# A change to a kernel

A Trainium2 kernel in raw Bass. Each change is traced through the code before it is run; then its result is given, and at the end why.

## The inputs

From the reference program:

~~~python
D_MODEL = 1024
BATCH = 1
SEQ = 256
DEPTH = 2
CHUNK = 64
PLE_DIM = 256
EPS = 1e-6
NEG_INF = -1e30
RET_HEADS = 4
RET_QK_DIM = 64
RET_V_DIM = 128
RET_ROPE_THETA = 10000.0
CA_HEADS = 8
CA_HEAD_DIM = 64
CA_BACK_CHUNKS = 8
CA_MAX_REL = 128
SW_Q_HEADS = 16
SW_KV_HEADS = 2
SW_HEAD_DIM = 64
SW_WINDOW = 128
SW_BACK_CHUNKS = SW_WINDOW // CHUNK - 1
ROPE_THETA = 500000.0
ROPE_DIM = SW_HEAD_DIM // 4
MOE_GROUPS = 4
MOE_EXPERTS_PER_GROUP = 4
MOE_TOP_K = 2
MOE_D_FF = 512
N_EVEN = (DEPTH + 1) // 2
N_ODD = DEPTH // 2
EVEN_IN_WIDTH = 2 * RET_HEADS * RET_QK_DIM + 2 * RET_HEADS * RET_V_DIM + 3 * CA_HEADS * CA_HEAD_DIM
EVEN_MIX_WIDTH = RET_HEADS * RET_V_DIM + CA_HEADS * CA_HEAD_DIM
ODD_IN_WIDTH = (SW_Q_HEADS + 2 * SW_KV_HEADS) * SW_HEAD_DIM
ODD_MIX_WIDTH = SW_Q_HEADS * SW_HEAD_DIM
kernel_name = "hybrid_streaming_retention_chunkattn_swa_hmoe"
~~~

The reference program's inputs, by name, type and shape:

~~~text
x: float32 [1, 256, 1024]
p: float32 [2, 1, 256, 256]
norm_mix: float32 [2, 1024]
norm_ffn: float32 [2, 1024]
norm_ple: float32 [2, 1024]
final_norm: float32 [1024]
even_w_in: float32 [1, 1024, 3072]
even_ret_gn: float32 [1, 512]
even_rel_bias: float32 [1, 8, 257]
even_w_out: float32 [1, 1024, 1024]
odd_w_qkv: float32 [1, 1024, 1280]
odd_b_qkv: float32 [1, 1280]
odd_sinks: float32 [1, 16]
odd_w_out: float32 [1, 1024, 1024]
odd_b_out: float32 [1, 1024]
moe_w_group: float32 [2, 1024, 4]
moe_b_group: float32 [2, 4]
moe_w_router: float32 [2, 1024, 4, 4]
moe_b_router: float32 [2, 4, 4]
moe_w_gate: float32 [2, 4, 4, 1024, 512]
moe_w_up: float32 [2, 4, 4, 1024, 512]
moe_w_down: float32 [2, 4, 4, 512, 1024]
ple_w_proj: float32 [2, 256, 1024]
ple_w_gate: float32 [2, 1024, 1024]
~~~

## The kernel

This version passes the check below. Parts that the changes do not touch are left out, as marked.

~~~python
from contextlib import ExitStack
import numpy as np
import concourse.bass as bass
from concourse import mybir
F32 = mybir.dt.float32
F32R = mybir.dt.float32r
I32 = mybir.dt.int32
ALU = mybir.AluOpType
ACT = mybir.ActivationFunctionType
AX = mybir.AxisListType
P = 128
D = 1024
KD = D // P
SEQ = 256
TT = SEQ // P
# ... lines 16 to 26 left out
NE = G * E
# ... lines 28 to 31 left out
SLOTS = 2 * SEQ
# ... lines 33 to 47 left out
    slot, before, landed, second = {}, {}, {}, {}
# ... lines 49 to 61 left out
    for l, (u0, after, slots) in enumerate(((U_MOE0, U_HALVES0, BETWEEN_SLOTS), (U_MOE1, U_HALVES1, END_SLOTS))):
# ... lines 63 to 81 left out
        half = dim // 2
# ... lines 83 to 122 left out
def build(nc, x, p, norm_mix, norm_ffn, norm_ple, final_norm, even_w_in, even_ret_gn, even_rel_bias, even_w_out,
# ... lines 124 to 128 left out
    with ExitStack() as ctx:
# ... lines 130 to 132 left out
        def sem(name):
            if name not in named:
                named[name] = ctx.enter_context(nc.semaphore(name))
            return named[name]
        W = sb("weights", [P, NSLOT, UN])
        H = sb("residual", [P, TT, D])
        XB = sb("normalised", [P, 2 * TT * D])
        C = sb("constants", [P, C_N])
        NW = sb("norm_weights", [P, 6, KD])
        GN = sb("ret_gn", [P, 4])
        WR = sb("router_weights", [P, 2, KD, 20])
# ... lines 144 to 148 left out
        RT = sb("router_temps", [P, 480])
# ... lines 150 to 152 left out
        with nc.sbuf_tensor("rows_split", [P, 2, TT, D], F32R) as HL:
# ... lines 154 to 162 left out
        XE = sb("expert_rows", [P, 2, KD, BLK])
# ... lines 164 to 170 left out
        LASTSQ, FIRSTSQ = RT[:, 0:1], RT[:, 1:2]
        SM = RT[:, 80:144].rearrange("p (n h) -> p n h", n=4)
        ES = RT[:, 144:176].rearrange("p (t h) -> p t h", t=TT)
        B = [ctx.enter_context(nc.psum_tensor(f"bank{n}", [P, 512], F32)) for n in range(8)]
        XT = XB[:, TT * D:2 * TT * D].rearrange("p (k s) -> p k s", k=KD)
# ... lines 176 to 200 left out
        BNS = RT[:, 0:48].rearrange("p (t h n) -> p t h n", t=TT, h=RH)
        BNA = RT[:, 48:64].rearrange("p (t h n) -> p t h n", t=TT, h=RH)
        BNE = RT[:, 64:72]
        BNR = RT[:, 72:80]
        HR0 = RT[:, 180:182]
# ... lines 206 to 218 left out
        XS = XB[:, 0:KD * SLOTS].rearrange("p (k s) -> p k s", k=KD)
# ... lines 220 to 222 left out
        HSP = [HL[:, part] for part in range(2)]
# ... lines 224 to 229 left out
        def rstd(kn, t):
            return ST[:, kn, 4 + t:5 + t]
# ... lines 232 to 266 left out
        def _(sp):
# ... lines 268 to 276 left out
            def cols(n, w, a, width=512):
                put(n, unit(n)[:, 0:KD * width].rearrange("p (k n) -> p k n", k=KD),
                    w[:, a:a + width].rearrange("(p k) n -> p k n", p=P))
            def rows(n, w, a):
                put(n, unit(n).rearrange("p (k n) -> p k n", k=KD), w[:, a:a + 512].rearrange("(k p) n -> p k n", p=P))
            def paired_rows(n, w, a):
                reusable(n)
                for g in range(SKV):
                    sp.dma_start(unit(n)[64 * g:64 * g + 64, :].rearrange("p (k n) -> p k n", k=KD),
                                 w[512 * g:512 * g + 512, a:a + 512].rearrange("(k p) n -> p k n", p=64))\
                        .then_inc(landed(n)[0], 16)
            def load(srcs, e, m, dst, done):
                s = srcs[m][e]
                if m < 2:
                    sp.dma_start(dst, s.rearrange("(p k) f -> p (k f)", p=P)).then_inc(done, 16)
                else:
                    sp.dma_start(dst.rearrange("p (j n) -> p j n", j=2), s.rearrange("(j p c) d -> p j (c d)", j=2, c=2))\
                        .then_inc(done, 16)
            def experts(l, u0):
                srcs = (wg_d, wu_d, wd_d)
                def load_half(e, m, n, half, done):
# ... lines 298 to 302 left out
                    sp.dma_start(dst, src).then_inc(done, 16)
                def half_reusable(n, half):
# ... lines 305 to 310 left out
                    else:
                        l0, e0, m0 = before[0]
                        done = ("y_halves", "y_ready") if m0 == 2 else ("gate_up_halves", "gate_up_ready")
                        sp.wait_ge(sem(done[half]), NE * l0 + e0 + 1)
# ... lines 315 to 352 left out
            sp.dma_start(H[:, 0, :], x[0, 0:P, :]).then_inc(sem("x0_landed"), 16)
            order = [0, 512, 1536, 2048, 2560, 1024]
            for half in range(2):
                sp.dma_start(unit(U_IN).rearrange("p (k n) -> p k n", k=KD)[:, 4 * half:4 * half + 4, :],
                             even_w_in[0][:, order[0]:order[0] + 512].rearrange("(p k) n -> p k n", p=P)
                             [:, 4 * half:4 * half + 4, :]).then_inc((landed(U_IN)[0], sem("first_unit_rest"))[half], 16)
            sp.dma_start(H[:, 1, :], x[0, P:SEQ, :]).then_inc(sem("x1_landed"), 16)
            sp.dma_start(C[:, P:], const[:, P:]).then_inc(sem("const_landed"), 16)
            cols(U_IN + 1, even_w_in[0], order[1])
# ... lines 362 to 365 left out
            for u in range(2, 6):
                cols(U_IN + u, even_w_in[0], order[u])
# ... lines 368 to 370 left out
            def ple(l, gate, halves):
                put(halves, unit(halves)[:, 0:2 * D].rearrange("p (k n) -> p k n", k=2),
                    ple_w_proj[l].rearrange("(k p) n -> p k n", p=P))
                for c in range(2):
                    cols(gate + c, ple_w_gate[l], 512 * c)
            ple(0, U_GATE0, U_HALVES0)
            sp.dma_start(unit(U_HALVES0)[:, 2 * D:4 * D].rearrange("p (k n) -> p k n", k=KD),
                         odd_w_qkv[0][:, 1024:1280].rearrange("(p k) n -> p k n", p=P)).then_inc(sem("qkv_rest_landed"), 16)
            cols(U_QKV, odd_w_qkv[0], 0)
            cols(U_QKV + 1, odd_w_qkv[0], 512)
# ... lines 381 to 392 left out
        def _(pool):
            pool.memset(HALF[:, :], -0.5).then_inc(sem("half_set"), 1)
            def power(kn):
                for t in range(TT):
                    pool.wait_ge(sem("ms_ready"), 2 * kn + t + 1)
                    pool.tensor_tensor(rstd(kn, t), ST[:, kn, 2 + t:3 + t], HALF[:, 0:1], ALU.pow)\
                        .then_inc(sem("rstd_ready"), 1)
            pool.dma_start(NW[:, 0, :], norm_mix[0].rearrange("(p k) -> p k", p=P)).then_inc(sem("first_norm_landed"), 16)
# ... lines 401 to 403 left out
            for n, w in enumerate((norm_mix, norm_ffn, norm_ple)):
                for l in range(2):
                    if n + l > 0:
                        pool.dma_start(NW[:, 3 * l + n, :], w[l].rearrange("(p k) -> p k", p=P)).then_inc(small, 16)
# ... lines 408 to 417 left out
            def experts(l):
# ... lines 419 to 421 left out
                pool.wait_ge(sem("rows_ready"), 8 * (l + 1))
# ... lines 423 to 442 left out
            for t in range(TT):
                pool.wait_ge(sem("hT_ready"), 2 * (2 * 3 + t) + 2)
                pool.wait_ge(sem("squares_ready"), 2 * 3 + t + 1)
                pool.tensor_tensor(H[:, t, :], H[:, t, :], BO, ALU.add).then_inc(sem("bo_added"), 1)
# ... lines 447 to 451 left out
        def _(pe):
            def transposes(kn, t, banks):
                if kn == 0:
                    pe.wait_ge(sem(f"x{t}_landed"), 16)
                else:
                    pe.wait_ge(sem("h_updates"), h_done(kn - 1, t))
                for half in range(2):
                    for kk in range(4):
                        mm = pe.transpose(B[banks[half]][:, tok(kk)], H[:, t, 4 * half + kk:D:KD], ident)
                    mm.then_inc(sem("hT_ready"), 1)
# ... lines 462 to 464 left out
            def project_part(n, t, bank, half, done, width=512, first=0):
                if half == 0:
                    s, v = landed(n)
                    pe.wait_ge(s, v)
                elif n == U_IN:
                    pe.wait_ge(sem("first_unit_rest"), 16)
                w = unit(n)[:, first:first + KD * width].rearrange("p (k n) -> p k n", k=KD)
                for k in range(4 * half, 4 * half + 4):
                    mm = pe.matmul(B[bank][:, 0:width], XT[:, k, tok(t)], w[:, k, :], start=(k == 0), stop=(k == KD - 1))
                if half == 1:
                    mm.then_inc(sem(done), 1)
            def project_rows(n, t, bank, done, width=512, first=0):
                for half in range(2):
                    project_part(n, t, bank, half, done, width, first)
            def in_unit(u, t):
                if u >= 2:
                    pe.wait_ge(sem("in_by_dve" if t == 0 else "in_by_act"), u - 1)
                project_rows(U_IN + u, t, 2 * (u % 2) + t, "in_ready")
# ... lines 483 to 591 left out
            pe.wait_ge(sem("in_by_act"), 5)
            probs0(0)
            scores0(2)
            probs0(1)
            scores0(3)
            in_unit(5, 1)
            values0(0)
            values0(1)
            pe.wait_ge(sem("ret_out"), 1)
            turn_rows(RET, 0, 1, "ret_turned")
            probs0(2)
            scores0(4)
            probs0(3)
            scores0(5)
            pe.wait_ge(sem("att0_out"), 1)
            turn_rows(MIXA, 0, 0, "mix0_turned")
            values0(2)
            values0(3)
            mixed0(0)
            project_rows(U_OUT0, 0, 0, "out0_ready")
            probs0(4)
            probs0(5)
            values0(4)
            values0(5)
            project_rows(U_OUT0 + 1, 0, 1, "out0_ready")
            pe.wait_ge(sem("ret_out"), 2)
            turn_rows(RET, 1, 3, "ret_turned")
            pe.wait_ge(sem("att0_out"), 2)
            turn_rows(MIXA, 1, 2, "mix0_turned")
            mixed0(1)
            def experts(l, u0):
                kn, out, done = 3 * l + 1, (U_OUT0, U_OUT1)[l], f"out{l}_ready"
                def logits(t, half):
                    pe.wait_ge(sem("xT_by_act" if half else "xT_by_dve"), 2 * kn + t + 1)
                    for k in range(4 * half, 4 * half + 4):
                        mm = pe.matmul(B[0][:, t * 20:(t + 1) * 20], XT[:, k, tok(t)], WR[:, l, k, :],
                                       start=(k == 0), stop=(k == KD - 1))
                    return mm
                def unread(n):
                    for _ in range(n):
# ... lines 632 to 644 stand in the diff
                pe.wait_ge(sem("chosen"), l + 1)
                M = RT[:, 100:132].rearrange("p (t e) -> p t e", t=TT)
                low, one = C[:, C_LOW:C_LOW + P], C[:, C_ONE:C_ONE + P]
                pe.matmul(B[2][:, 0:NE], one, M[:, 0, :], start=True, stop=False)
                pe.matmul(B[2][:, 0:NE], one, M[:, 1, :], start=False, stop=True).then_inc(sem("counts_ready"), 1)
# ... lines 650 to 660 stand in the diff
                                           stop=(t + part == TT))
                        if t == 1:
                            mm.then_inc(sem("rows_ready"), 1)
                def spread():
                    pe.wait_ge(sem("gates_ready"), l + 1)
                    pe.wait_ge(sem("rows_by_act"), 4 * (l + 1))
                    pe.wait_ge(sem("rows_by_dve"), 4 * (l + 1))
                    for c in range(4):
                        pe.matmul(B[6][:, tok(c)], RT[:, 404 + c:405 + c].to_broadcast([P, P]), ident, start=True, stop=True)
                    for c in range(4):
                        mm = pe.matmul(B[7][:, tok(c)], RT[:, 86 + c:87 + c].to_broadcast([P, P]), ident, start=True, stop=True)
                    mm.then_inc(sem("srow_ready"), 1)
                def gate_up(bank, rows, slots, second, halves, parts=(0, 1)):
                    for k in range(4 * parts[0], 4 * parts[-1] + 4):
                        if k == KD // 2:
                            second()
                        for j in range(2):
                            a = k * FF + j * (FF // 2)
                            mm = pe.matmul(bank[j * BLK:(j + 1) * BLK, :].rearrange("p (m f) -> p m f", m=2), rows[:, k, :],
                                           W[:, slots, a:a + FF // 2], start=(k == 0), stop=(k == KD - 1))
                        if k == KD // 2 - 1 and halves is not None:
                            mm.then_inc(halves, 1)
                    return mm
                def turned_back():
                    for c in range(2):
                        mm = pe.transpose(B[6][:, c * P:(c + 1) * P], US[:, c:2 * P:2], ident)
                    return mm
                def down(bank, hid, wd, second, halves):
                    for f in range(KF):
                        if f == KF // 2:
                            second()
                        for half in range(2):
                            mm = pe.matmul(bank[half * BLK:(half + 1) * BLK, :], hid[:, 2 * (f % 2) + f // 2, :],
                                           wd[:, f, half * 512:(half + 1) * 512], start=(f == 0), stop=(f == KF - 1))
                        if f == KF // 2 - 1 and halves is not None:
                            mm.then_inc(halves, 1)
                    return mm
                def scatter(par, start, t, stop=False, ready=None):
                    for part in range(2):
                        if ready is not None:
# ... lines 701 to 814 left out
            def ple(l, gate, halves):
# ... lines 816 to 832 left out
                project_rows(gate, 0, gate_bank(0, 0), "pg_ready")
                project_rows(gate + 1, 0, gate_bank(0, 1), "pg_ready")
                p_product(1)
                xt_ready(kn, 1)
                project_rows(gate, 1, gate_bank(1, 0), "pg_ready")
                if l == 0:
                    transposes(3, 0, (pp_bank(0, 0), pp_bank(0, 1)))
                if l == 0:
                    project_rows(gate + 1, 1, gate_bank(1, 1), "pg_ready")
                else:
                    s, v = landed(gate + 1)
                    pe.wait_ge(s, v)
                    w = unit(gate + 1).rearrange("p (k n) -> p k n", k=KD)
                    for c, bank in enumerate((gate_bank(1, 1), 5)):
                        if c == 1:
                            pe.wait_ge(sem("pg_tanh"), 6)
                        for k in range(KD):
                            mm = pe.matmul(B[bank][:, 0:256], XT[:, k, tok(1)], w[:, k, 256 * c:256 * c + 256],
                                           start=(k == 0), stop=(k == KD - 1))
# ... lines 852 to 888 left out
            def values1(n):
                t, g, heads = odd_group(n)
                pe.wait_ge(sem("pt1_copied"), n + 1)
                half, cols = slice(64 * g, 64 * g + 64), slice(P + 64 * g, P + 64 * g + 64)
                if t == 0:
                    pe.wait_ge(sem("qkv_added"), 4)
                    pe.wait_ge(sem("k1T_copied"), 2)
                    mm = pe.matmul(B[heads[0] % 2][half, :], KV[:, 0, cols], PT1[n % 2], start=True, stop=True)
                else:
# ... lines 898 to 900 left out
                    mm = pe.matmul(dst[:, :, 64:P], KV[:, 1, cols], prob[:, :, 64:P], start=True, stop=True)
# ... lines 902 to 905 left out
            def project_kv(t):
                pe.wait_ge(sem("qkv_rest_landed"), 16)
                project_rows(U_HALVES0, t, t, "qkv_ready", width=256, first=2 * D)
# ... lines 909 to 911 left out
            project_rows(U_QKV, 0, 4, "qkv_ready")
            transposes(3, 1, (2, 3))
            project_rows(U_QKV + 1, 0, 5, "qkv_ready")
# ... lines 915 to 918 left out
            project_part(U_QKV, 1, 6, 0, "qkv_ready")
            turn_k(1, 1)
            scores1(0)
            project_part(U_QKV, 1, 6, 1, "qkv_ready")
            scores1(1)
            project_part(U_QKV + 1, 1, 7, 0, "qkv_ready")
            probs1(0)
            scores1(2)
            project_part(U_QKV + 1, 1, 7, 1, "qkv_ready")
# ... lines 928 to 939 left out
            project_part(U_OUT1, 0, 0, 0, "out1_ready")
            probs1(4)
            scores1(6)
            project_part(U_OUT1, 0, 0, 1, "out1_ready")
# ... lines 944 to 946 left out
            project_part(U_OUT1 + 1, 0, 1, 0, "out1_ready")
            values1(5)
            probs1(6)
            project_part(U_OUT1 + 1, 0, 1, 1, "out1_ready")
# ... lines 951 to 957 left out
        def _(act):
            def squares(kn, t):
# ... lines 960 to 965 left out
                act.activation(JUNK, H[:, t, :], ACT.Square, accum_out=ST[:, kn, t:t + 1]).then_inc(sem("squares_ready"), 1)
            def xt_evac(kn, t, bank):
                act.wait_ge(sem("hT_ready"), 2 * (2 * kn + t) + 2)
                for kk in range(4):
                    i = act.activation(XT[:, 4 + kk, tok(t)], B[bank][:, tok(kk)], ACT.Copy, scale=NW[:, kn, 4 + kk:5 + kk])
# ... lines 971 to 983 left out
            def in_evac(u):
# ... lines 985 to 988 left out
                act.activation(dst[u][:, 1, :], B[2 * (u % 2) + 1][:, :], ACT.Copy, scale=rstd(0, 1)).then_inc(sem("in_by_act"), 1)
            def even_heads(g):
                return (4, 128) if g < 2 else (2, 256)
            def exps0(g):
                nh, keys = even_heads(g)
                act.wait_ge(sem("max0_ready"), g + 1)
                for i in range(nh):
# ... lines 996 to 998 left out
                    act.activation(s, s, ACT.Exp, bias=SM[:, t, h:h + 1], accum_out=SM[:, 2 + t, h:h + 1])\
# ... lines 1000 to 1004 left out
                copy(PT0[g % 2][:, :], B[probs_bank(g)][:, :]).then_inc(sem("pt0_copied"), 1)
            def rg_tanh(t):
                act.wait_ge(sem("in_ready"), 10 + t + 1)
                act.wait_ge(sem("rstd_halved"), 1)
                act.activation(THR[:, t, :], B[2 + t][:, :], ACT.Tanh, scale=HR0[:, t:t + 1]).then_inc(sem("rg_tanh"), 1)
            def mix_evac0(t):
                act.wait_ge(sem("mix0_turned"), t + 1)
                copy(XT[:, 4:8, tok(t)], quad(B[2 * t])).then_inc(sem("mix0T_by_act"), 1)
            in_evac(0)
            in_evac(1)
            act.wait_ge(sem("rqk_turned"), 2)
            copy(RT4[:, 2:4, :].rearrange("p c s -> p (c s)"), B[5][:, :]).then_inc(sem("rqkT_by_act"), 1)
            in_evac(2)
            in_evac(3)
            act.wait_ge(sem("aqk_turned"), 2)
            copy(AQT[:, 2:4, :].rearrange("p c s -> p (c s)"), B[5][:, :]).then_inc(sem("aqkT_by_act"), 1)
            act.wait_ge(sem("aqk_turned"), 4)
            copy(AKT[:, 2:4, :].rearrange("p c s -> p (c s)"), B[5][:, :]).then_inc(sem("aqkT_by_act"), 1)
            in_evac(4)
            exps0(0)
            exps0(1)
            rg_tanh(0)
            pt_evac0(0)
            pt_evac0(1)
            exps0(2)
            exps0(3)
            rg_tanh(1)
            pt_evac0(2)
            pt_evac0(3)
            mix_evac0(0)
            exps0(4)
            exps0(5)
            pt_evac0(4)
            pt_evac0(5)
            mix_evac0(1)
            def experts(l, u0):
                kn = 3 * l + 1
                for t in range(TT):
                    squares(kn, t)
                    xt_evac(kn, t, 5 + 2 * t)
# ... lines 1045 to 1054 stand in the diff
                    if NE * l + e >= 2:
                        act.wait_ge(sem("gate_up_ready"), NE * l + e - 1)
                    copy(XE[:, e % 2, part], XS[:, part, bass.ds(off, BLK)]).then_inc(sem(done), 1)
                def rows_evac(k):
                    act.wait_ge(sem("rows_ready"), 8 * l + k + 1)
                    act.activation(XS[:, k, :], B[k][:, :], ACT.Copy, scale=NW[:, kn, k:k + 1]).then_inc(sem("rows_by_act"), 1)
                act.wait_ge(sem("table_ready"), 2 * l + 1)
                offs = [act.value_load(TBL[0:1, e:e + 1], min_val=0, max_val=LAST) for e in range(2)]
                for half in range(2):
                    rows_evac(4 * half)
                    rows_evac(4 * half + 2)
                    act.wait_ge(sem("rows_by_act"), 4 * l + 2 * half + 2)
# ... lines 1067 to 1072 stand in the diff
                def step(e):
                    v = NE * l + e
                    if e < NE:
                        act.wait_ge(sem("gate_up_ready"), v + 1)
                        if v >= 1:
                            act.wait_ge(sem("ag_ready"), v)
                        act.activation(TH, B[gu_bank(e)][:, 0:256], ACT.Tanh, scale=0.5).then_inc(sem("th_ready"), 1)
                    if e < NE - 2:
                        rows(e + 2)
                    if 1 <= e <= NE:
                        act.wait_ge(sem("y_ready"), v)
                        if e >= 3:
                            act.wait_ge(sem("sc_done"), (NE - 1) * l + e - 2)
                        copy(YS[:, (e - 1) % 2, :], B[7 if e < NE else 4][:, :]).then_inc(sem("ys_ready"), 1)
                for e in range(NE + 1):
                    step(e)
                act.wait_ge(sem("table_ready"), 2 * l + 2)
                novf = act.value_load(TBL[0:1, 16:17], min_val=0, max_val=MAXOV - 1)
                with act.If(novf > 0):
                    act.wait_ge(sem("sc_done"), (NE - 1) * (l + 1))
                    with act.Fori(0, novf) as b:
                        off = act.value_load(TBL[0:1, bass.ds(b + 17, 1)], min_val=0, max_val=LAST)
                        act.wait_ge(ov_sem(l, "used"), b + 1)
                        copy(XO, XS[:, :, bass.ds(off, BLK)]).then_inc(ov_sem(l, "copies"), 1)
                        ov_wait(act, l, b, "gate_up")
                        act.activation(TH, B[4][:, 0:256], ACT.Tanh, scale=0.5).then_inc(ov_sem(l, "copies"), 1)
                        ov_wait(act, l, b, "y")
                        copy(YS[:, 0, :], B[7][:, :]).then_inc(ov_sem(l, "copies"), 1)
            def turned_rows(l, t):
                kn = 3 * l + 2
                xt_evac(kn, t, gate_bank(t, 1))
                squares(kn, t)
            def gate_tanh(l, t, half):
                act.wait_ge(sem("rstd_ready"), 2 * (3 * l + 2) + t + 1)
                act.wait_ge(sem("pg_ready"), 4 * l + 2 * t + half + 1)
                act.activation(THG[:, t, half * 512:(half + 1) * 512], B[gate_bank(t, half)][:, :], ACT.Tanh,
                               scale=rstd(3 * l + 2, t)).then_inc(sem("pg_tanh"), 1)
            experts(0, U_MOE0)
            turned_rows(0, 0)
            turned_rows(0, 1)
# ... lines 1113 to 1123 left out
            def exps1(n):
# ... lines 1125 to 1128 left out
                for i, h in enumerate(heads):
                    act.activation(SC1[n % 2][:, tok(i)], B[4 + n % 2][:, tok(i)], ACT.Exp, bias=SM[:, t, h:h + 1],
# ... lines 1131 to 1133 left out
                act.activation(ES[:, t, hs], ES[:, t, hs], ACT.Exp).then_inc(sem("sink_exp"), 1)
# ... lines 1135 to 1139 left out
            def mix_evac(t):
                act.wait_ge(sem("pv1_ready"), 4 * t + 4)
                copy(XT[:, 1:KD:2, tok(t)], quad(B[1 + 6 * t])).then_inc(sem("mix1T_by_act"), 1)
# ... lines 1143 to 1169 left out
            for c, bank in enumerate((gate_bank(1, 1), 5)):
                act.wait_ge(sem("pg_ready"), 8 + c)
                act.activation(THG[:, 1, 512 + 256 * c:768 + 256 * c], B[bank][:, 0:256], ACT.Tanh, scale=rstd(5, 1))\
# ... lines 1173 to 1176 left out
                act.activation(JUNK[:, a:b], H[:, 1, a:b], ACT.Square, accum_out=(ST[:, 6, 1:2], LASTSQ)[c])\
# ... lines 1178 to 1180 left out
            act.activation(OUTB[:, 1, 0:512], OUTB[:, 1, 0:512], ACT.Copy, scale=rstd(6, 1)).then_inc(sem("out_by_act"), 1)
        @block.vector
        def _(dve):
            steps = [0]
            def then(ins):
                steps[0] += 1
                ins.then_inc(sem("dve_steps"), 1)
                dve.wait_ge(sem("dve_steps"), steps[0])
# ... lines 1189 to 1193 left out
            def xt_evac(kn, t, bank):
                dve.wait_ge(sem("hT_ready"), 2 * (2 * kn + t) + 1)
                dve.tensor_tensor(XT[:, 0:4, tok(t)], quad(B[bank]), NW[:, kn, 0:4].unsqueeze(2).to_broadcast([P, 4, P]),
                                  ALU.mult).then_inc(sem("xT_by_dve"), 1)
            def add_rows(t, half, bank):
                hh = H[:, t, half * 512:(half + 1) * 512]
# ... lines 1200 to 1211 left out
            def in_evac(u):
# ... lines 1213 to 1215 left out
                dve.tensor_scalar(dst[u][:, 0, :], B[2 * (u % 2)][:, :], rstd(0, 0), None, ALU.mult).then_inc(sem("in_by_dve"), 1)
            def scale0(g):
# ... lines 1218 to 1228 left out
                dve.tensor_reduce(SM[:, t, h0:h0 + 2 * nh - 1:2], sc, AX.X, ALU.max, negate=True)\
# ... lines 1230 to 1253 left out
            def gated(t):
# ... lines 1255 to 1257 left out
                dve.scalar_tensor_tensor(out=RET[:, t, :], in0=RET[:, t, :], scalar=rstd(0, t), in1=GATE[:, t, :],
# ... lines 1259 to 1285 left out
                dve.tensor_tensor(RP1[:, 2 * par:2 * par + 2, :], B[6 + par][:, 0:256].rearrange("p (h s) -> p h s", h=2),
                                  DEC[:, 2 * par:2 * par + 2, 0:P], ALU.mult).then_inc(sem("rs_decayed"), 1)
            in_evac(3)
            dve.wait_ge(sem("small_landed"), 15 * 16)
            then(dve.tensor_scalar(NSK, SK[:, :], -1.0, None, ALU.mult))
            then(dve.tensor_scalar(GN[:, :], GN[:, :], 0.5, None, ALU.mult))
            for t in range(TT):
                dve.wait_ge(sem("ro_ready"), t + 1)
                for h in range(RH):
                    i = dve.bn_stats(BNS[:, t, h, :], B[6 + t][:, h * RV:(h + 1) * RV])
            then(i)
            for t in range(TT):
                for h in range(RH):
                    i = dve.bn_aggr(BNA[:, t, h, :], BNS[:, t, h, :])
            then(i)
            dve.tensor_scalar(BNE.rearrange("p (t h) -> p t h", t=TT), BNA[:, :, :, 1], EPS, None, ALU.add)\
                .then_inc(sem("gn_ready"), 1)
            turned("aqk_turned", 1, AQT, "aqkT_by_dve")
            dve.wait_ge(sem("gn_rstd"), 1)
            for t in range(TT):
                for h in range(RH):
                    c = slice(h * RV, (h + 1) * RV)
                    i = dve.tensor_scalar(RET[:, t, c], B[6 + t][:, c], BNA[:, t, h, 0:1], BNR[:, 4 * t + h:4 * t + h + 1],
                                          ALU.subtract, ALU.mult)
                i.then_inc(sem("ret_normalised"), 1)
            in_evac(4)
            turned("aqk_turned", 3, AKT, "aqkT_by_dve")
            dve.wait_ge(sem("bias_copied"), 4)
            dve.wait_ge(sem("ret_normalised"), 2)
            scale0(0)
            scale0(1)
            gated(0)
            scale0(2)
            scale0(3)
            att_out0(0)
            ret_evac(0)
            scale0(4)
            scale0(5)
            gated(1)
            att_out0(1)
# ... lines 1326 to 1335 stand in the diff
                        if l == 0 or t == 1:
                            dve.wait_ge(sem(f"out{l}_ready"), 2 * t + half + 1)
                            if l == 1:
                                dve.wait_ge(sem("bo_added"), t + 1)
# ... lines 1340 to 1347 stand in the diff
                LG, LE = LGE[:, :, 0:4], LGE[:, :, 4:20]
                GB, GX, GS, GOH, EQ, MX = t3(20, 4), t3(36, 1), t3(38, 1), t3(40, 4), t3(58, 4), t3(66, 1)
# ... lines 1350 to 1355 stand in the diff
                OC, OFW = RT[:, 408:424], RT[:, 424:440]
                OVE, OVR, OVO, OVW, OC2 = (RT[:, 440 + 8 * n:448 + 8 * n] for n in range(5))
                MK, MK2 = RT[:, 180:196], RT[:, 196:212]
                rev = C[:, C_REV:C_REV + 4].unsqueeze(1).to_broadcast([P, TT, 4])
                dve.wait_ge(sem("logits_ready"), l + 1)
                for t in range(TT):
                    dve.wait_ge(sem("rstd_ready"), 2 * kn + t + 1)
                    i = dve.scalar_tensor_tensor(out=LGE[:, t, :], in0=B[0][:, t * 20:(t + 1) * 20], scalar=rstd(kn, t),
                                                 in1=BR[:, l, :], op0=ALU.mult, op1=ALU.add)
                then(i)
                then(dve.tensor_reduce(GX, LG, AX.X, ALU.max))
                then(dve.tensor_tensor(EQ, LG, wide(GX, 4), ALU.is_ge))
                then(dve.tensor_tensor(EQ, EQ, rev, ALU.mult))
                then(dve.tensor_reduce(MX, EQ, AX.X, ALU.max))
                dve.tensor_tensor(GOH, EQ, wide(MX, 4), ALU.is_equal)
                four = lambda a: a.rearrange("p (n i j) -> p n i j", i=E, j=E)
                le = LGE[:, :, 4:20].rearrange("p t (g e) -> p t g e", g=G)
                for t in range(TT):
                    one, other = le[:, t].unsqueeze(3).to_broadcast([P, G, E, E]), le[:, t].unsqueeze(2).to_broadcast([P, G, E, E])
                    dve.tensor_tensor(four(ABOVE)[:, 4 * t:4 * t + 4], other, one, ALU.is_gt)
                    i = dve.tensor_tensor(four(SAME)[:, 4 * t:4 * t + 4], other, one, ALU.is_equal)
                then(i)
                less = C[:, C_LESS:C_LESS + 16].unsqueeze(1).to_broadcast([P, TT * G, 16])
                then(dve.tensor_tensor(SAME.rearrange("p (n m) -> p n m", m=16), SAME.rearrange("p (n m) -> p n m", m=16),
                                       less, ALU.mult))
                then(dve.tensor_tensor(ABOVE, ABOVE, SAME, ALU.add))
                then(dve.tensor_reduce(RT[:, 244:276], ABOVE.rearrange("p (n j) -> p n j", j=E), AX.X, ALU.add))
                in_group = RT[:, 40:48].unsqueeze(2).to_broadcast([P, TT * G, E])
                by_group = lambda a: RT[:, a:a + 32].rearrange("p (n e) -> p n e", e=E)
                def picked(a, limit, op):
                    return dve.scalar_tensor_tensor(out=by_group(a), in0=by_group(244), scalar=limit, in1=in_group,
                                                    op0=op, op1=ALU.mult)
# ... lines 1388 to 1399 stand in the diff
                then(dve.tensor_tensor_scan(CI, ones, CNT, 0.0, ALU.mult, ALU.add))
                then(dve.tensor_tensor(OFF, CI, CNT, ALU.subtract))
# ... lines 1402 to 1411 stand in the diff
                    dve.scalar_tensor_tensor(out=PH[:, t, :], in0=IOTA, scalar=S1[:, t, :], in1=TMP[:, t, :],
                                             op0=ALU.is_equal, op1=ALU.add).then_inc(sem("onehots_ready"), 1)
# ... lines 1414 to 1420 stand in the diff
                dve.wait_ge(sem("second_exp"), l + 1)
                then(dve.tensor_scalar(W1, SEC, 1.0, None, ALU.add))
                then(dve.reciprocal(W1, W1))
                then(dve.tensor_tensor(W1, W1, GWT, ALU.mult))
                dve.tensor_tensor(W2, W1, SEC, ALU.mult).then_inc(sem("gates_ready"), 1)
                def row_slots(oc, start, first, end, valid, tmp):
                    then(dve.tensor_scalar(oc, start, C[:, C_PM:C_PM + 1], None, ALU.add))
                    dve.tensor_tensor(valid, oc, first, ALU.is_ge)
                    then(dve.tensor_tensor(tmp, oc, end, ALU.is_lt))
                    then(dve.tensor_tensor(valid, valid, tmp, ALU.mult))
                    then(dve.scalar_tensor_tensor(out=oc, in0=oc, scalar=1.0, in1=valid, op0=ALU.add, op1=ALU.mult))
                    then(dve.tensor_scalar(oc, oc, 1.0, None, ALU.subtract))
                row_slots(OC, OFW, OFF, CI, MK, MK2)
                def hidden_turned(par, done):
                    dve.tensor_copy(ACTT[par].rearrange("p f s -> p (f s)"), B[6][:, 0:KF * BLK]).then_inc(done, 1)
                def stepped(ins, done):
                    if done is None:
                        then(ins)
                    else:
                        ins.then_inc(done[0], 1)
                        dve.wait_ge(done[0], done[1])
                def slot_gates(par, col, spread=None, gates=None):
                    stepped(dve.scalar_tensor_tensor(out=SPREAD, in0=SROW.rearrange("p c s -> p (c s)"), scalar=col,
                                                     in1=WROW.rearrange("p c s -> p (c s)"), op0=ALU.is_equal, op1=ALU.mult),
                            spread)
                    stepped(dve.tensor_reduce(GATES[:, par:par + 1], SPREAD, AX.X, ALU.add), gates)
                def onehots(par, col, done, first=None):
                    stepped(dve.tensor_scalar(PTMP, SROW[:, 0, :], col, None, ALU.is_equal), first)
                    dve.scalar_tensor_tensor(out=PT2[:, par, :], in0=SROW[:, 1, :], scalar=col, in1=PTMP,
                                             op0=ALU.is_equal, op1=ALU.add).then_inc(done, 1)
                def hidden_rows(par, gu, done):
                    dve.scalar_tensor_tensor(out=US, in0=AG, scalar=GATES[:, par:par + 1], in1=gu[:, 256:512],
                                             op0=ALU.mult, op1=ALU.mult).then_inc(done, 1)
                def low_part(bank, par, done):
                    dve.tensor_tensor(PHT[:, par, :], bank[:, :], YS[:, par, :].bitcast(F32), ALU.subtract).then_inc(done, 1)
                for k in (1, 3, 5, 7):
                    dve.wait_ge(sem("rows_ready"), 8 * l + k + 1)
                    dve.tensor_scalar(XS[:, k, :], B[k][:, :], NW[:, kn, k:k + 1], None, ALU.mult).then_inc(sem("rows_by_dve"), 1)
                dve.wait_ge(sem("srow_copied"), l + 1)
                slot_gates(0, OC[:, 0:1])
                def step(e):
                    v = NE * l + e
                    if 2 <= e < NE:
                        dve.wait_ge(sem("ys_ready"), v - 1)
                        low_part(B[7], e % 2, sem("ys_low_ready"))
                    if 1 <= e <= NE:
                        dve.wait_ge(sem("act_turned"), v)
                        if v >= 3:
                            dve.wait_ge(sem("y_ready"), v - 2)
                        hidden_turned((e - 1) % 2, sem("actt_ready"))
                    if e < NE:
                        gu = B[gu_bank(e)]
                        dve.wait_ge(sem("th_ready"), v + 1)
                        dve.scalar_tensor_tensor(out=AG, in0=TH, scalar=1.0, in1=gu[:, 0:256], op0=ALU.add, op1=ALU.mult)\
                            .then_inc(sem("ag_ready"), 1)
                        dve.wait_ge(sem("ag_ready"), v + 1)
                        hidden_rows(e % 2, gu, sem("act_ready"))
                        if e >= 2:
                            dve.wait_ge(sem("sc_done"), (NE - 1) * l + e - 1)
                        onehots(e % 2, OC[:, e:e + 1], sem("pt2_ready"))
                    if e < NE - 1:
                        dve.wait_ge(sem("pt2_ready"), v + 1)
                        slot_gates((e + 1) % 2, OC[:, e + 1:e + 2])
                    if e in (3, 5):
                        k = (e - 3) // 2
                        dve.wait_ge(sem("pT_ready"), 2 * l + k + 1)
                        dve.tensor_copy(PINT[:, k, :], B[6][:, SEQ:2 * SEQ]).then_inc(sem("pT_copied"), 1)
                for e in range(6):
                    step(e)
                g3 = [g.rearrange("p (b e) -> p b e", b=MAXOV) for g in GRID]
                wide_e = lambda a: a.unsqueeze(1).to_broadcast([P, MAXOV, NE])
                then(dve.tensor_scalar(NBK, CNT, float(BLK), None, ALU.is_gt))
                for n in range(2, SEQ // BLK):
                    then(dve.scalar_tensor_tensor(out=NBK, in0=CNT, scalar=float(n * BLK), in1=NBK,
                                                  op0=ALU.is_gt, op1=ALU.add))
                then(dve.tensor_tensor_scan(NI, ones, NBK, 0.0, ALU.mult, ALU.add))
                then(dve.tensor_tensor(NBK, NI, NBK, ALU.subtract))
                dve.wait_ge(sem("grids_ready"), 2 * (l + 1))
                then(dve.tensor_tensor(g3[2], g3[0], wide_e(NBK), ALU.is_ge))
                then(dve.tensor_tensor(g3[3], g3[0], wide_e(NI), ALU.is_lt))
                then(dve.tensor_tensor(g3[2], g3[2], g3[3], ALU.mult))
                then(dve.tensor_tensor(g3[3], g3[2], g3[1], ALU.mult))
                then(dve.tensor_reduce(OVE, g3[3], AX.X, ALU.add))
                then(dve.tensor_tensor(g3[3], g3[2], wide_e(CI), ALU.mult))
                then(dve.tensor_reduce(OVR, g3[3], AX.X, ALU.add))
                then(dve.tensor_tensor(g3[3], g3[0], wide_e(NBK), ALU.subtract))
# ... lines 1507 to 1509 left out
                then(dve.tensor_reduce(OVO, g3[3], AX.X, ALU.add))
# ... lines 1511 to 1543 left out
            def update(l, t, half):
# ... lines 1545 to 1549 left out
                dve.scalar_tensor_tensor(out=H[:, t, c], in0=THG[:, t, c], scalar=0.5, in1=H[:, t, c],
# ... lines 1551 to 1566 left out
            def qkv_add(t, m):
# ... lines 1568 to 1572 left out
                return dve.scalar_tensor_tensor(out=dst, in0=B[bank][:, 0:width], scalar=rstd(3, t),
# ... lines 1574 to 1604 left out
            def max1(n):
# ... lines 1606 to 1611 left out
                then(dve.tensor_reduce(ES[:, t, hs], s, AX.X, ALU.max))
# ... lines 1613 to 1626 left out
            def mix_evac(t):
                dve.wait_ge(sem("pv1_ready"), 4 * t + 2)
                dve.tensor_copy(XT[:, 0:KD:2, tok(t)], quad(B[6 * t])).then_inc(sem("mix1T_by_dve"), 1)
# ... lines 1630 to 1674 left out
            def finished(t):
                dve.wait_ge(sem("fw_landed"), 16)
                dve.wait_ge(sem("rstd_ready"), 2 * 6 + t + 1)
                dve.scalar_tensor_tensor(out=OUTB[:, t, :], in0=H[:, t, :], scalar=rstd(6, t), in1=FW,
# ... lines 1679 to 1682 left out
            for c in range(2):
# ... lines 1684 to 1687 left out
                dve.scalar_tensor_tensor(out=H[:, 1, a], in0=THG[:, 1, a], scalar=0.5, in1=H[:, 1, a],
                                         op0=ALU.mult, op1=ALU.add).then_inc(sem("h_updates"), 1)
                if c == 0:
                    dve.wait_ge(sem("h_updates"), h_done(5, 1))
                    dve.tensor_tensor(OUTB[:, 1, 0:768], H[:, 1, 0:768], FW[:, 0:768], ALU.mult).then_inc(sem("weighted"), 1)
# ... lines 1693 to 1699 left out
            dve.scalar_tensor_tensor(out=OUTB[:, 1, 768:D], in0=H[:, 1, 768:D], scalar=rstd(6, 1), in1=FW[:, 768:D],
                                     op0=ALU.mult, op1=ALU.mult)
            dve.tensor_scalar(OUTB[:, 1, 512:768], OUTB[:, 1, 512:768], rstd(6, 1), None, ALU.mult).then_inc(sem("out_ready"), 1)
# ... lines 1703 to 1721 left out
~~~

## The check

Each version is built for the chip and then run in the instruction-level simulator with its race detector on. The run must end, and the outputs must be finite and agree with the reference within bounds. A version can fail by a data race, a semaphore race, a deadlock, NaN or inf, wrong values, a read of memory that it has not written, or a refusal by the build. The simulator fills memory that was never written with NaN and refuses most reads of bytes that still belong to an earlier tile.

## Change 1, to the kernel above

~~~diff
--- before.py
+++ after.py
@@ -632,13 +632,12 @@
                         pe.matmul(B[3][:, 0:P], ident, ident, start=True, stop=True)
                 project_rows(out, 1, 2, done)
                 transposes(kn, 0, (4, 5))
-                project_part(out + 1, 1, 3, 0, done)
+                project_rows(out + 1, 1, 3, done)
                 if l == 0:
                     pe.wait_ge(sem("small_landed"), 15 * 16)
                 logits(0, 0)
+                transposes(kn, 1, (6, 7))
                 logits(0, 1)
-                project_part(out + 1, 1, 3, 1, done)
-                transposes(kn, 1, (6, 7))
                 logits(1, 0)
                 logits(1, 1).then_inc(sem("logits_ready"), 1)
                 unread(12)
@@ -650,11 +649,12 @@
                 pe.matmul(B[1][:, 0:NE], low, M[:, 0, :], start=True, stop=True)
                 pe.matmul(B[1][:, NE:2 * NE], one, M[:, 0, :], start=True, stop=False)
                 pe.matmul(B[1][:, NE:2 * NE], low, M[:, 1, :], start=False, stop=True).then_inc(sem("ranks_ready"), 1)
-                unread(9)
+                unread(8)
                 def gathered(group, t):
                     if group == 0:
                         pe.wait_ge(sem("onehots_ready"), 2 * l + t + 1)
-                        pe.wait_ge(sem("hs_low"), 2 * l + t + 1)
+                    if group == 0 or t == 1:
+                        pe.wait_ge(sem("hs_low"), 3 * l + 1 + t * (group + 1))
                     for k in range(4 * group, 4 * group + 4):
                         for part in range(2):
                             mm = pe.matmul(B[k][:, :], HSP[part][:, t, k:D:KD], PH[:, t, :], start=(t + part == 0),
@@ -1045,10 +1045,6 @@
                     act.wait_ge(sem(f"out{l}_ready"), 3)
                     act.wait_ge(sem("rstd_ready"), 2 * kn + t + 1)
                     act.activation(HSP[0][:, t, :], H[:, t, :], ACT.Copy, scale=rstd(kn, t)).then_inc(sem("hs_high"), 1)
-                act.wait_ge(sem("g_below_max"), l + 1)
-                act.activation(RT[:, 20:28], RT[:, 20:28], ACT.Exp).then_inc(sem("g_exp"), 1)
-                act.wait_ge(sem("second_below_first"), l + 1)
-                act.activation(RT[:, 84:86], RT[:, 84:86], ACT.Exp).then_inc(sem("second_exp"), 1)
                 def rows(e, off=None, part=slice(0, KD), done="xe_ready"):
                     if off is None:
                         off = act.value_load(TBL[0:1, e:e + 1], min_val=0, max_val=LAST)
@@ -1067,6 +1063,11 @@
                     act.wait_ge(sem("rows_by_dve"), 4 * l + 2 * half + 2)
                     for e in range(2):
                         rows(e, offs[e], slice(4 * half, 4 * half + 4), ("xe_first", "xe_ready")[half])
+                    if half == 0:
+                        act.wait_ge(sem("g_below_max"), l + 1)
+                        act.activation(RT[:, 20:28], RT[:, 20:28], ACT.Exp).then_inc(sem("g_exp"), 1)
+                        act.wait_ge(sem("second_below_first"), l + 1)
+                        act.activation(RT[:, 84:86], RT[:, 84:86], ACT.Exp).then_inc(sem("second_exp"), 1)
                 act.wait_ge(sem("srow_ready"), l + 1)
                 copy(SROW.rearrange("p c s -> p (c s)"), B[6][:, :])
                 act.activation(WROW.rearrange("p c s -> p (c s)"), B[7][:, :], ACT.Copy, scale=0.5).then_inc(sem("srow_copied"), 1)
@@ -1326,10 +1327,11 @@
             ret_evac(1)
             def experts(l, u0):
                 kn = 3 * l + 1
-                def rows_low(t):
+                def rows_low(t, a=0, b=KD):
+                    cols = lambda ap: ap.rearrange("p (m k) -> p m k", k=KD)[:, :, a:b]
                     dve.wait_ge(sem("hs_high"), 2 * l + t + 1)
-                    dve.scalar_tensor_tensor(out=HSP[1][:, t, :], in0=H[:, t, :], scalar=rstd(kn, t),
-                                             in1=HSP[0][:, t, :].bitcast(F32), op0=ALU.mult, op1=ALU.subtract)\
+                    dve.scalar_tensor_tensor(out=cols(HSP[1][:, t, :]), in0=cols(H[:, t, :]), scalar=rstd(kn, t),
+                                             in1=cols(HSP[0][:, t, :].bitcast(F32)), op0=ALU.mult, op1=ALU.subtract)\
                         .then_inc(sem("hs_low"), 1)
                 for t in range(TT):
                     for half in range(2):
@@ -1340,8 +1342,7 @@
                             add_rows(t, half, 2 * t + half)
                     mean_square(kn, t)
                     xt_evac(kn, t, 4 + 2 * t)
-                    if t == 0:
-                        rows_low(t)
+                    rows_low(t, 0, KD if t == 0 else 4)
                 t3 = lambda a, n: RT[:, a:a + 2 * n].rearrange("p (t n) -> p t n", t=TT)
                 wide = lambda ap, n: ap.to_broadcast([P, TT, n])
                 LGE = t3(140, 20)
@@ -1350,6 +1351,7 @@
                 M1, M2, SEC, W1, W2, GWT = t3(56, 1), t3(90, 1), t3(84, 1), t3(86, 1), t3(88, 1), t3(92, 1)
                 M = t3(100, NE)
                 O1, O2, ORD, SLT = t3(180, NE), t3(212, NE), t3(244, NE), t3(276, NE)
+                SLT2 = t3(148 + 300, NE)
                 ABOVE, SAME = XB[:, 2560:2688], XB[:, 2688:2816]
                 CNT, NBK, CI, NI, OFF = (RT[:, 308 + 16 * n:324 + 16 * n] for n in range(5))
                 S1, S2 = t3(404, 1), t3(406, 1)
@@ -1388,12 +1390,6 @@
                 picked(100, 2.0, ALU.is_lt).then_inc(sem("chosen"), 1)
                 picked(180, 0.0, ALU.is_equal)
                 then(picked(212, 1.0, ALU.is_equal))
-                dve.tensor_tensor(GB, LG, wide(GX, 4), ALU.subtract).then_inc(sem("g_below_max"), 1)
-                then(dve.tensor_tensor(SLT, O1, LE, ALU.mult))
-                then(dve.tensor_reduce(M1, SLT, AX.X, ALU.add))
-                then(dve.tensor_tensor(SLT, O2, LE, ALU.mult))
-                then(dve.tensor_reduce(M2, SLT, AX.X, ALU.add))
-                dve.tensor_tensor(SEC, M2, M1, ALU.subtract).then_inc(sem("second_below_first"), 1)
                 dve.wait_ge(sem("counts_ready"), l + 1)
                 then(dve.tensor_copy(CNT, B[2][:, 0:NE]))
                 ones = C[:, C_ONE:C_ONE + NE]
@@ -1402,10 +1398,10 @@
                 dve.wait_ge(sem("ranks_ready"), l + 1)
                 then(dve.tensor_tensor(SLT, B[1][:, 0:32].rearrange("p (t e) -> p t e", t=TT),
                                        OFF.unsqueeze(1).to_broadcast([P, TT, NE]), ALU.add))
-                then(dve.tensor_tensor(O1, O1, SLT, ALU.mult))
-                then(dve.tensor_reduce(S1, O1, AX.X, ALU.add))
-                then(dve.tensor_tensor(O2, O2, SLT, ALU.mult))
-                then(dve.tensor_reduce(S2, O2, AX.X, ALU.add))
+                dve.tensor_tensor(ORD, O1, SLT, ALU.mult)
+                then(dve.tensor_tensor(SLT2, O2, SLT, ALU.mult))
+                dve.tensor_reduce(S1, ORD, AX.X, ALU.add)
+                then(dve.tensor_reduce(S2, SLT2, AX.X, ALU.add))
                 dve.wait_ge(sem("iota_ready"), l + 1)
                 for t in range(TT):
                     then(dve.tensor_scalar(TMP[:, t, :], IOTA, S2[:, t, :], None, ALU.is_equal))
@@ -1414,7 +1410,13 @@
                 one = slice(0, 1)
                 then(dve.tensor_scalar(OFW, OFF, float(LAST), None, ALU.min))
                 dve.tensor_copy(TBL[0:1, 0:NE], OFW[one]).then_inc(sem("table_ready"), 1)
-                rows_low(1)
+                rows_low(1, 4, KD)
+                dve.tensor_tensor(GB, LG, wide(GX, 4), ALU.subtract).then_inc(sem("g_below_max"), 1)
+                then(dve.tensor_tensor(SLT, O1, LE, ALU.mult))
+                then(dve.tensor_reduce(M1, SLT, AX.X, ALU.add))
+                then(dve.tensor_tensor(SLT, O2, LE, ALU.mult))
+                then(dve.tensor_reduce(M2, SLT, AX.X, ALU.add))
+                dve.tensor_tensor(SEC, M2, M1, ALU.subtract).then_inc(sem("second_below_first"), 1)
                 dve.wait_ge(sem("g_exp"), l + 1)
                 then(dve.tensor_reduce(GS, GB, AX.X, ALU.add))
                 then(dve.reciprocal(GWT, GS))
~~~

### Trace

1. Inventory, in diff order.
- PE `experts`: `project_part(out + 1, 1, 3, 0/1)` becomes `project_rows(out + 1, 1, 3, done)`. `transposes(kn, 1, (6, 7))` moves between `logits(0, 0)` and `logits(0, 1)`. Banks 0, 3, 6, 7.
- PE: `unread(9)` becomes `unread(8)`. `gathered` waits on `hs_low` at `3 * l + 1 + t * (group + 1)`, for group 0 or t == 1.
- ACT: the `g_below_max`/`g_exp` and `second_below_first`/`second_exp` exponentials leave their place before the row evacuation.
- ACT: the same four lines reappear inside `for half in range(2)` at the end of half 0.
- DVE `rows_low(t, a, b)`: writes only columns with k in a:b of `HSP[1]`. Called as (0, 0, 8), then (1, 0, 4), later (1, 4, 8).
- DVE: new `SLT2 = t3(448, NE)`, that is RT 448:480.
- DVE: the GB/M1/M2/SEC block is removed ahead of `counts_ready`.
- DVE: slot products go to ORD and SLT2 instead of overwriting O1 and O2, with fewer `then` waits.
- DVE: the GB/M1/M2/SEC block is placed after `rows_low(1, 4, KD)`.

2. PE reorder. `logits(0, 0)` waits `xT_by_dve` at 2*kn+1 and starts the bank 0 group at k = 0. The transposes write banks 6 and 7, so they clear no bits in bank 0. `logits(0, 1)` then accumulates k 4 to 7 without start. `logits(1, 0)` starts only after group t = 0 is finished, on disjoint columns. The Trainium skill (PSUM) says that a start clears the bits of the whole bank but not the data, so the completed t = 0 sums survive. Could the earlier transposes block? They wait for `h_updates` of t = 1, which needs `out{l}_ready` 4, and `project_rows(out + 1, 1, 3, done)` now precedes them whole. That order is sound.

3. `hs_low` counts. Increments per layer: t = 0 once, t = 1 twice, so 3. For l = 0 the waits are group 0: t = 0 gives 1, t = 1 gives 2; group 1, t = 1 gives 3. For l = 1 they are 4, 5, 6. Group 1, t = 0 has no wait, but its columns were written whole at count 3*l+1, which PE has already passed. Column check: `HSP[part][:, t, k:D:KD]` reads elements 8m + k, and `"p (m k) -> p m k"` with a:b selects exactly those. Group 0 needs k 0 to 3, written by (1, 0, 4). Counts and columns agree. DVE writing k 4 to 7 while PE reads k 0 to 3 touches interleaved but distinct elements.

4. Is the early `rows_low(1, 0, 4)` able to wait for ever? It needs `hs_high` at 2*l+2. ACT raises that after `squares(kn, 1)`, `xt_evac(kn, 1, 7)` and `rstd_ready`. The evacuation needs `transposes(kn, 1)`, whose PE predecessors need only t = 0 evacuations and `small_landed`; `rstd_ready` needs `mean_square(kn, 1)`, which DVE has issued earlier. No loop there. Its operands are SBUF on VectorE with a per-partition scalar, and the views stay three-dimensional.

5. SLT2 at RT 448:480. RT is [P, 480], so the end is exact. OVR, OVO, OVW and OC2 occupy 448 to 480 and are first written in this layer after step(5), far later on the same queue. SLT2 is written by `then(dve.tensor_tensor(SLT2, O2, SLT, ALU.mult))` before it is reduced. ORD is RT 244:276, whose old content (the counts above) was last read by `picked(212, ...)`, which is waited on.

6. ORD is written without a wait of its own, then SLT2 carries the wait. The Trainium skill calls the VectorE queue strict FIFO and warns that a same-engine read-after-write is not safe with nothing in between. Here the wait on SLT2's completion stands between ORD's write and `dve.tensor_reduce(S1, ORD, ...)`. The S1 write is covered likewise by the wait on S2. Closed by those two `then` lines.

7. The moved block reads O1, O2, LE, LG and GX later than before. O1 and O2 keep their one-hots since the products no longer land in them. LE lies in RT 140:180, and no printed write between touches it. MK at 180:196 and MK2 at 196:212, which overlap O1, are written in `row_slots`, after the block. The values would be right.

8. Now the exponentials. Do ACT and DVE still meet? ACT in l = 0, in queue order:
- `table_ready` at 1, two `value_load`s;
- half 0: `rows_evac(0)`, `rows_evac(2)`, then `act.wait_ge(sem("rows_by_act"), 2)`, then `act.wait_ge(sem("rows_by_dve"), 4 * l + 2 * half + 2)`, that is 2;
- two `rows` copies with `xe_first`;
- only then `g_below_max` at 1 and the Exp that increments `g_exp`, then the Exp that increments `second_exp`.

DVE in l = 0, in queue order:
- `table_ready` to 1, `rows_low(1, 4, KD)`, GB with `g_below_max`, the M1/M2 chain, SEC with `second_below_first`;
- `dve.wait_ge(sem("g_exp"), l + 1)`, that is 1;
- GS and what follows, `dve.wait_ge(sem("second_exp"), l + 1)`, W1, W2 with `gates_ready`, `row_slots(OC, ...)`;
- only then `for k in (1, 3, 5, 7)`, whose bodies increment `rows_by_dve`.

9. Does another increment of `rows_by_dve` exist that could free ACT? The one printed site gives four per layer. PE's `spread` waits `rows_by_dve` at `4 * (l + 1)` and ACT's own waits are 4*l+2 and 4*l+4, which match four per layer with no other source. At l = 0 the count is 0 when ACT waits for 2. Another source of `g_exp`? The only increment is the Exp that ACT cannot reach.

So ACT waits on DVE's k = 1 and 3 evacuations, and DVE waits on ACT's `g_exp` before it may issue them. In the old order ACT raised `g_exp` and `second_exp` before `rows_evac`, which is why the two could meet.

10. Does PE or Pool offer a way out? PE's gathers complete (`hs_low` reaches 3) and raise `rows_ready` to 8, then `spread` waits on `gates_ready`. Neither raises `g_exp` or `rows_by_dve`. The cycle holds on every schedule, in the first layer.

11. Weighing. The gather counts, the aliases and the one-hot survival hold up. The interleaved DVE write beside PE's gather is a disjoint access and only a faint chance of a race report. The cycle between `rows_by_dve` and `g_exp` is certain and stops the run in layer 0, ahead of any output. The forecast is a deadlock.

Verdict before the run: it deadlocks (chance of passing: 2 in 100).

### Result

The version deadlocked.

~~~text
DeadlockException: Deadlock detected!
simulate(): machine quiescent with 9 timeline(s) still parked — deadlock:
  Core 0: ACT waits for DVE, DVE waits for ACT.
  The program has branches, so an instruction said to be still to come may never run.
  Core 0: ACT is stuck at I-6099 (FusedRegOps, just before kernel.py:973): rows_by_dve (Sem203) is 0 and must be >= 2. DVE I-4826 (TensorScalarPtr, kernel.py:1460) would add 1, but comes 14 instructions after I-4802, where DVE is stuck; 7 more instructions would add to it.
  Core 0: DVE is stuck at I-4802 (TensorReduce, kernel.py:1421): g_exp (Sem245) is 0 and must be >= 1. ACT I-3551 (Activation, kernel.py:1068) would add 1, but comes 4 instructions after I-6099, where ACT is stuck; 1 more instruction would add to it.
  Core 0: SP is stuck at I-98 (DMACopy, kernel.py:303): gate_up_halves (Sem128) is 0 and must be >= 1. PE I-1105 (Matmult, kernel.py:679) would add 1, but comes 8 instructions after I-1097, where PE is stuck; 31 more instructions would add to it.
  Core 0: PE is stuck at I-1097 (EventSemaphore, just before kernel.py:679): xe_first (Sem200) is 0 and must be >= 1. ACT I-3544 (Activation, kernel.py:973) would add 1, but comes 1 instruction after I-6099, where ACT is stuck; 3 more instructions would add to it.
  Core 0: PL is stuck at I-603 (Iota, kernel.py:423): rows_ready (Sem154) is 4 and
~~~

## Trying a fix

Steps 8 and 9 found it: ACT holds at rows_by_dve 0 of 2, DVE at g_exp 0 of 1, each increment behind the other's wait. Both exponentials must precede ACT's rows_by_dve wait; placed after rows_evac(2), they still follow the first evacuations.

~~~diff
--- before.py
+++ after.py
@@ -1060,8 +1060,4 @@
                     rows_evac(4 * half)
                     rows_evac(4 * half + 2)
-                    act.wait_ge(sem("rows_by_act"), 4 * l + 2 * half + 2)
-                    act.wait_ge(sem("rows_by_dve"), 4 * l + 2 * half + 2)
-                    for e in range(2):
-                        rows(e, offs[e], slice(4 * half, 4 * half + 4), ("xe_first", "xe_ready")[half])
                     if half == 0:
                         act.wait_ge(sem("g_below_max"), l + 1)
@@ -1069,4 +1065,8 @@
                         act.wait_ge(sem("second_below_first"), l + 1)
                         act.activation(RT[:, 84:86], RT[:, 84:86], ACT.Exp).then_inc(sem("second_exp"), 1)
+                    act.wait_ge(sem("rows_by_act"), 4 * l + 2 * half + 2)
+                    act.wait_ge(sem("rows_by_dve"), 4 * l + 2 * half + 2)
+                    for e in range(2):
+                        rows(e, offs[e], slice(4 * half, 4 * half + 4), ("xe_first", "xe_ready")[half])
                 act.wait_ge(sem("srow_ready"), l + 1)
                 copy(SROW.rearrange("p c s -> p (c s)"), B[6][:, :])
~~~

ACT's first two evacuations need only rows_ready 3, and the message shows 4. The exponentials then need only DVE work ahead of its g_exp wait, so DVE reaches k = 1 and 3 and raises rows_by_dve to 2. xe_first then frees PE for the second gather. Counts and operands stay as they were. A race hidden behind the deadlock, in the split hs_low writes or an unprinted alias of SLT2, is the remaining, smaller risk. Chance of passing: 88 in 100.

The patched version passed the check.

The patched version passed in the simulator and was not run on a chip. The patch cures the fault and keeps the rest of the change. It gives up part of the Exps' delay: half 0's `xe_first` copies now wait for DVE's `second_below_first`. "Both exponentials must precede" is too strong: DVE's k = 1 and 3 evacuations could instead go ahead of its `g_exp` wait. "Frees PE for the second gather" rests in part on left-out lines: the message shows PE parked on `xe_first` with `rows_ready` at 4, but not where the second gather stands on PE.

## Why change 1 failed

The deciding rule comes from the code: each engine runs its own stream in order, and neither wait can be met. In the kernel before the change the same DVE order was harmless, because ACT raised `g_exp` and `second_exp` before the row evacuation. A chip would hang too, as the Trainium skill (Debugging Trainium Hangs) counts unsatisfiable semaphore waits among causes; not run.

The trace in hindsight. Steps 8 and 9 decided it, and the message bears out four increments of `rows_by_dve` per layer (one plus seven more over two layers).

Step 10 is false in "raise `rows_ready` to 8". It stood at 4, and PE was parked on `xe_first`, ahead of the second group's t = 1 gathers and of `spread`; the caller's order is in left-out lines, so the step was a guess. Its "`hs_low` reaches 3" is true, since `rows_low(1, 4, KD)` stands ahead of DVE's `g_exp` wait, but PE did not get that far in gathering.

Step 4 is false in "need only t = 0 evacuations and `small_landed`": `project_part` also waits on `landed(n)`, and `transposes` waits on `h_updates`.

The patched version passed with the split `hs_low` counts, SLT2 and the moved reads, so the simulator raises no objection to them.

To carry over. When an instruction that raises a semaphore moves behind a wait on its own engine, list what the engine raising that wait's semaphore must itself wait for first, directly or through other engines, and check that the moved increment is not among it.
